# S5 and HGRN mixer, grouped attention and feed-forward layers over 512 tokens

A Trainium2 kernel in Tile, and a series of changes to it. Each change is traced through the code, then its result is given.

Each weight block is loaded by `nc.sync` into `stage`, split by ScalarE and VectorE into float32r parts `hi` and `lo`, and multiplied by `mm3` as three accumulating matmuls into one PSUM bank. In `attention`, `att_proj` writes queries and keys of one group into `out`, applies the rotary tables `self.cs` and `self.sn`, and returns the result, which `att_products` stores in `pairs[hp]["qk"][g]`. `att_scores` forms the scores of group 0 over blocks of consecutive tokens and those of groups 1 and 2 over tokens with the same residue modulo 4, and `att_merge` combines both sides with the values from `att_values`. The strings in `PROG` set most of the order in which the generator chains and the products beside them are traced. Waits between engines and DMAs follow from the tracked tile accesses, and a tile's slot is reused only after all accessors of the earlier tile have finished.

## The inputs

The reference program's inputs, by name, type and shape:

~~~text
x: float32 [1, 512, 1024]
positions: int32 [1, 512]
norm_mix: float32 [2, 1024]
norm_ffn: float32 [2, 1024]
norm_final: float32 [1024]
mix_w_in: float32 [1, 1024, 2560]
mix_w_out: float32 [1, 1024, 1024]
s5_A_re: float32 [1, 32, 64]
s5_A_im: float32 [1, 32, 64]
s5_log_dt: float32 [1, 32]
s5_B_re: float32 [1, 32, 64, 16]
s5_B_im: float32 [1, 32, 64, 16]
s5_C_re: float32 [1, 32, 16, 64]
s5_C_im: float32 [1, 32, 16, 64]
s5_D: float32 [1, 32, 16]
s5_glu_w: float32 [1, 512, 512]
s5_glu_b: float32 [1, 512]
hgrn_gamma: float32 [2, 512]
hgrn_norm: float32 [1, 512]
att_w_qkv: float32 [1, 1024, 4608]
att_w_o: float32 [1, 512, 1024]
ffn_w_in: float32 [2, 1024, 5632]
ffn_conv_w: float32 [2, 3, 5632]
ffn_conv_b: float32 [2, 5632]
ffn_w_out: float32 [2, 2816, 1024]
~~~

## The kernel

This version passes the check below. Parts that the changes do not touch are left out, as marked.

~~~python
import math
from contextlib import ExitStack
import numpy as np
import concourse.bass as bass
import concourse.tile as tile
from concourse import mybir
F32 = mybir.dt.float32
F32R = mybir.dt.float32r
I32 = mybir.dt.int32
AF = mybir.ActivationFunctionType
OP = mybir.AluOpType
D = 1024
T = 512
KD = 8
FF = 2816
NF = FF // 128
EPS = 1e-6
PI = math.pi
INV2PI = 1.0 / (2.0 * PI)
MAGIC = 12582912.0
C1 = 6.28125
C2 = 2.0 * PI - C1
TURN_HI = float(np.float32(INV2PI))
TURN_LO = INV2PI - TURN_HI
TWOPI = 6.283185
NEG = -1e30
BF = mybir.dt.bfloat16
LN2A = 0.693359375
LN2B = math.log(2.0) - LN2A
def _const():
# ... lines 31 to 39 left out
    for l in range(5):
        B = 1 << l
# ... lines 42 to 50 left out
    c["freq"] = np.where(d < 16, freq[d % 8], 0.0)[:, None]
    c["rsgn"] = np.where(d < 8, -1.0, 1.0)[:, None]
    mask = np.ascontiguousarray(c.pop("mask").astype(np.float32))
    off, cols, n = {}, [], 0
    for name, a in c.items():
        off[name] = (n, n + a.shape[1])
        n += a.shape[1]
        cols.append(a)
    return mask, off, np.ascontiguousarray(np.concatenate(cols, 1).astype(np.float32))
MASK, COFF, CONST = _const()
NC1 = COFF["ident"][1]
ORDER = "g0 g1 f0 q0 v v v v q1 f1 g2 q3 f2 g3 f3 q2".split()
MIX = (4, 5), (0, 1), (2, 3, 6, 7)
PTB = 8
ATT_ORDER = "01 02 00 v0 11 12 10 va 21 22 20 31 32 30 vb".split()
PROG = [
    (
        "ah.b...h.....haa.h..aaab....b.b..h..h..aah.hab..bh...h...b.hhb..aah.b.aa.h..hbb.ah.aabb..h.a..a.a..h"
        "h.h.hh.ba.hh...h.h..h....aha"),
    (
        "k..hhhh.k..kkk.hkhh..khkh.kh..hk..k...hkkk..kkkhkk.h..khh.h.h.khkk"),
    (
        "....m.m.s..s......s...mm..ss....s.m.mm....s.m............s.s...m...mm...ss......s.m....m....s.s....m"
        ".m.....s.ms.m......s.s.m..sm.....s.....m...s.....m..........sm...ms.....smsm........s.mmm...s.....s."
        "...m..sm.....m.....s....s.....m.m.mss..s.s..m........s.m....s.....mm........ms..ms...m..s.s........."
        "s.s.s....mm.......m.smm..s...m..s.")]
class Weights:
    def __init__(self, k, ap, unit, first=0):
        self.k, self.ap, self.unit = k, ap, unit
        self.n = ap.shape[1] // unit
        self.per = max(1, 2048 // unit)
        self.loaded = self.used = 0
        self.queue = []
        self.first = first
    def load(self, parts=1):
        k, u, at = self.k, self.unit, self.loaded
        n = 1 if at < self.first else min(self.per, self.n - at)
        stage = k.wst.tile([128, 2048], F32, name="stg")
        self.loaded += n
        self.queue += [stage[:, i * u:i * u + u] for i in range(n)]
        c = n * u // parts
        for p in range(parts):
            k.nc.sync.dma_start(stage[:, c * p:c * p + c], self.ap[:, at * u + c * p:at * u + c * p + c])
            yield
    def split(self, parts=1):
        k, nc, u = self.k, self.k.nc, self.unit
        if not self.queue:
            for _ in self.load():
                pass
        s = self.queue.pop(0)
        hi = k.wsp.tile([128, 1024], F32R, name="whi")
        lo = k.wsp.tile([128, 1024], F32R, name="wlo")
        for p in range(parts):
            c = slice(u * p // parts, u * (p + 1) // parts)
            nc.scalar.activation(hi[:, c], s[:, c], AF.Copy)
            nc.vector.tensor_tensor(lo[:, c], s[:, c], hi[:, c].bitcast(F32), op=OP.subtract)
            yield hi, lo
    def next(self):
        for t in self.split():
            pass
        return t
class Chains:
    def __init__(self):
        self.live = []
    def add(self, chain):
        self.live.append(chain)
    def step(self):
        for c in list(self.live):
            if next(c, self) is self:
                self.live.remove(c)
    def drain(self, kind=None):
        while [c for c in self.live if kind is None or c.__name__ == kind]:
            self.step()
class Kernel:
    def __init__(self, tc, a, out):
        self.tc, self.nc, self.a, self.out = tc, tc.nc, a, out
    def run(self):
        tc, nc = self.tc, self.nc
        with ExitStack() as ctx:
            P = lambda name, bufs=1, **kw: ctx.enter_context(tc.tile_pool(name=name, bufs=bufs, **kw))
# ... lines 131 to 136 left out
            self.cst = self.cp.tile([128, CONST.shape[1]], F32, name="cst")
            for name, (u, v) in COFF.items():
                setattr(self, name, self.cst[:, u:v])
            self.gn = self.cp.tile([128, 5, KD], F32, name="gn")
            self.s5a = self.cp.tile([128, 3, 32], F32, name="s5a")
            warm = self.cp.tile([128, 2], F32, name="warm")
            nc.vector.memset(warm[:, 0:1], 1.0)
            nc.scalar.activation(warm[:, 1:2], warm[:, 0:1], AF.Copy)
            self.big = P("big")
            self.layer0()
# ... lines 147 to 149 left out
    def mm3(self, pt, sh, sl, mh, ml, first, last):
        mm = self.nc.tensor.matmul
        mm(pt, sh, mh, start=first, stop=False)
        mm(pt, sl, mh, start=False, stop=False)
        mm(pt, sh, ml, start=False, stop=last)
    def split(self, hi, lo, x, hi_out=None, lo_out=None):
        nc = self.nc
        nc.scalar.activation(hi, x, AF.Copy)
        nc.vector.tensor_tensor(lo, x, hi.bitcast(F32), op=OP.subtract)
    def accbank(self):
        return self.acc.tile([128, T], F32, name="pt")
    def auxbank(self):
        return self.aux.tile([128, T], F32, name="px")
    def rsqrt(self, y, x, pool, n):
        V = self.nc.vector
        t = pool.tile([128, n], F32, name="rqt")
        i = pool.tile([128, n], I32, name="rqi")
        V.tensor_scalar(i, x.bitcast(I32), -0.5, 1597463007.0, op0=OP.mult, op1=OP.add)
        g = i.bitcast(F32)
        for s in range(3):
            V.scalar_tensor_tensor(t, g, -0.5, g, op0=OP.mult, op1=OP.mult)
            V.tensor_tensor(t, t, x, op=OP.mult)
            V.scalar_tensor_tensor(y, t, 1.5, g, op0=OP.add, op1=OP.mult)
            g = y
    def norm(self, gi, split=True):
        self.ngi, self.nsplit = gi, split
        if split:
            self.xh = self.xp.tile([128, KD, T], F32R, name="xh")
            self.xl = self.xp.tile([128, KD, T], F32R, name="xl")
        else:
            self.hg = self.xp.tile([128, KD, T], F32, name="xh")
        self.ss = [self.xp.tile([128, T], F32, name=f"ss{i}") for i in range(2)]
    def norm_add(self, i, x, first=False, t=slice(0, T)):
        nc = self.nc
        g = self.gn[:, self.ngi, i:i + 1]
        if self.nsplit:
            nc.scalar.activation(self.xh[:, i], x, AF.Copy, scale=g)
            nc.vector.scalar_tensor_tensor(self.xl[:, i], x, g, self.xh[:, i].bitcast(F32), op0=OP.mult, op1=OP.subtract)
        ss = self.ss[i % 2]
        if 1 < i < KD - 1 or t.start == 0 and i == KD - 1:
            self.sq = self.xp.tile([128, T], F32, name=f"sq{i % 2}")
        sq = ss if i < 2 else self.sq
        if i % 2 or first:
            nc.scalar.activation(sq[:, t], x, AF.Square)
        else:
            nc.gpsimd.tensor_tensor(sq, x, x, op=OP.mult)
        if 1 < i < KD - 1:
            (nc.vector if i % 2 or first else nc.gpsimd).tensor_tensor(ss, ss, sq, op=OP.add)
        if i == KD - 2:
            nc.vector.tensor_tensor(ss, ss, self.ss[1], op=OP.add)
        if i == KD - 1:
            self.ss[1] = sq
            if self.nsplit:
                nc.vector.tensor_tensor(self.ss[0], self.ss[0], sq, op=OP.add)
        if not self.nsplit:
            nc.scalar.activation(self.hg[:, i, t], x, AF.Copy, scale=g)
    def rms_cols(self, blocks=(0, 1, 2, 3), bank=None):
        nc, ss = self.nc, self.ss
        u, n = blocks[0], len(blocks)
        pn = (bank or self.auxbank)()
        parts = 1 if self.nsplit else 2
        for i in range(parts):
            for b in blocks:
                x = ss[i][:, 128 * b:128 * b + 128] if b < 4 else ss[i].rearrange("p (i r) -> p r i", r=4)[:, b - 4]
                for q in range(0, 128, 32):
                    nc.tensor.matmul(pn[q:q + 32, b:b + 1], x[:, q:q + 32], self.meanw, start=(i == 0 and b == u), stop=(i == parts - 1 and b == blocks[-1]))
        rc = self.xp.tile([128, 8], F32, name="rc")
        ms = self.xp.tile([128, 8], F32, name="ms")
        r = slice(u, u + n)
        nc.vector.tensor_scalar(ms[:, r], pn[:, r], EPS, None, op0=OP.add)
        self.rsqrt(rc[:, r], ms[:, r], self.xp, n)
        return rc
    def rms_rows(self, rc, copy=True, blocks=(0, 1, 2, 3), bank=None):
        nc = self.nc
        pb = (bank or self.auxbank)()
        for b in blocks:
            nc.tensor.transpose(pb[:, 128 * b:128 * b + 128], rc[:, b:b + 1].to_broadcast([128, 128]), self.ident)
        if not copy:
            return pb
        rs = self.xp.tile([128, T], F32, name="rs")
        nc.scalar.activation(rs, pb, AF.Copy)
        return rs
    def proj(self, w):
        for pt in self.proj_parts(w):
            pass
        return pt
    def proj_parts(self, w):
        xh, xl = self.xh, self.xl
        hi, lo = w.next()
        pt = self.accbank()
        for q in range(KD):
            b = slice(128 * q, 128 * q + 128)
            self.mm3(pt, hi[:, b], lo[:, b], xh[:, q], xl[:, q], q == 0, q == KD - 1)
            if q % 2:
                yield pt
    def turns(self, r, x, tmp):
        V = self.nc.vector
        V.tensor_scalar(tmp, x, INV2PI, MAGIC, op0=OP.mult, op1=OP.add)
        V.tensor_scalar(tmp, tmp, -MAGIC, None, op0=OP.add)
        V.scalar_tensor_tensor(r, tmp, -C1, x, op0=OP.mult, op1=OP.add)
        V.scalar_tensor_tensor(r, tmp, -C2, r, op0=OP.mult, op1=OP.add)
        V.tensor_scalar(tmp, r, TURN_HI, None, op0=OP.mult)
        V.scalar_tensor_tensor(r, r, TURN_LO, tmp, op0=OP.mult, op1=OP.add)
        V.tensor_scalar(r, r, 0.5, -0.5, op0=OP.min, op1=OP.max)
    def frac(self, eng, x, tmp):
        eng.tensor_scalar(tmp, x, MAGIC, -MAGIC, op0=OP.add, op1=OP.add)
        eng.tensor_tensor(x, x, tmp, op=OP.subtract)
    def sincos(self, s, c, r, scale=TWOPI):
        A = self.nc.scalar
        A.activation(s, r, AF.Sin, scale=scale)
        A.activation(c, r, AF.Sin, scale=0.5 * TWOPI)
        A.activation(c, c, AF.Square)
        A.activation(c, c, AF.Copy, scale=-2.0, bias=1.0)
    def exp(self, out, x, pool, n):
        V = self.nc.vector
        t = lambda name, d=F32: pool.tile([128, n], d, name=name)
        k, r, p, e = t("ek"), t("er"), t("ep"), t("ee", I32)
        V.tensor_scalar(r, x, 88.0, -100.0, op0=OP.min, op1=OP.max)
        V.tensor_scalar(k, r, 1.0 / math.log(2.0), MAGIC, op0=OP.mult, op1=OP.add)
# ... lines 269 to 277 left out
    def layer0(self):
        tc, nc, a = self.tc, self.nc, self.a
        with ExitStack() as ctx:
            P = lambda name, bufs=1, **kw: ctx.enter_context(tc.tile_pool(name=name, bufs=bufs, **kw))
            self.w1, self.nb = P("w10"), 5
            self.wk = wk = P("wk0", 2)
            self.dr = P("dr0", 2, space=bass.MemoryType.DRAM)
            x = self.big.tile([128, KD, T], F32, name="H")
# ... lines 286 to 327 left out
            self.u = self.w1.tile([128, 4, T], F32, name="u")
            self.gate = [self.w1.tile([128, T], F32, name=f"gg{h}") for h in range(4)]
            self.v = self.w1.tile([128, 4, T], F32, name="v")
            ch = Chains()
            with tc.tile_pool(name="s50", bufs=2) as self.s5p, tc.tile_pool(name="s51", bufs=1) as self.s51:
# ... lines 333 to 337 left out
                hb = self.w1.tile([128, KD, T], F32, name="hb")
                self.heads, self.s5_busy, self.z, self.s5_done = {}, False, None, []
                self.chains = chains = dict(a=self.s5_chain(0), b=self.s5_chain(1), h=self.hgrn_heads(range(3), hb, self.w1.tile([128, 4, 128], F32, name="attd"), rs))
                self.program(PROG[0], self.products(w, rs), chains, "ab")
            with tc.tile_pool(name="mo", bufs=1) as mo:
                hb = mo.tile([128, KD, T], F32, name="hb")
                chains["k"] = self.hgrn_heads([3], hb, mo.tile([128, 4, 128], F32, name="attd3"), rs)
                self.mh = mo.tile([128, 6, T], F32R, name="mh")
                self.ml = mo.tile([128, 6, T], F32R, name="ml")
# ... lines 347 to 354 left out
    def parts(self, ks):
        i = {k: n for n, k in enumerate((0, 1, 2, 3, 6, 7))}
        return [(self.mo[:, k - 4], self.mo[:, k - 2]) if k in (4, 5) else (self.mh[:, i[k]], self.ml[:, i[k]]) for k in ks]
    def program(self, text, fill, chains, end):
        for c in text:
            next(fill if c == "." else chains[c], None)
        for _ in fill:
            pass
        left = list(end)
        while left:
            left = [c for c in left if next(chains[c], self) is not self]
    def products(self, w, rs):
        nc, vs = self.nc, None
        for what in ORDER:
# ... lines 369 to 382 left out
    def first_mix(self):
        self.z = self.xp.tile([128, KD, T], F32R, name="xh")
        for ft in self.s5_done:
            self.split(self.z[:, ft], self.z[:, 4 + ft], self.u[:, ft])
        while self.heads.get("done", 0) < 2:
            next(self.chains["h"])
        self.mo = self.xp.tile([128, KD, T], F32R, name="xl")
        for g in range(2):
            self.split(self.mo[:, g], self.mo[:, 2 + g], self.gate[g])
        self.h = self.big.tile([128, KD, T], F32, name="H")
        yield from self.mix_out("w_mo0", self.parts(MIX[0]), True)
    def more_products(self):
        yield from self.glu(self.z)
        yield from self.mix_out("w_mo1", self.parts(MIX[1]))
    def hgrn_heads(self, heads, buf, ad, rs):
        self.nc.gpsimd.memset(ad, 0.0)
        for h in heads:
            while f"f{h}" not in self.heads or f"q{h}" not in self.heads:
                yield
            yield from self.hgrn_head(h, self.heads[f"f{h}"], self.heads[f"q{h}"], buf, ad, rs)
            self.heads["done"] = self.heads.get("done", 0) + 1
            yield
    def tmp(self):
        return self.wk.tile([128, T], F32, name="b", bufs=self.nb)
    def hgrn_small(self):
        nc, w1 = self.nc, self.w1
        V = nc.vector
        t = lambda name, *s: w1.tile([128, *s], F32, name=name)
# ... lines 411 to 436 left out
    def hgrn_head(self, h, pf, pq, buf, ad, rs):
# ... lines 438 to 464 left out
        for l in range(9):
            B = 1 << l
# ... lines 467 to 512 left out
        ms, rr = (w1.tile([128, 4], F32, name=n) for n in ("hms", "hrr"))
# ... lines 514 to 528 left out
    def hgrn_inner(self, s1, m, ad):
        nc = self.nc
        V = nc.vector
        V.tensor_tensor(m, s1, self.hmask[:, None, :].to_broadcast([128, 4, 112]), op=OP.mult)
        for l in range(5):
            B = 1 << l
            d = m[:, :, 80:112].rearrange("p c (n two b) -> p c n two b", two=2, b=B)[:, :, :, 1]
            V.tensor_tensor(d, d, m[:, :, 16 * l:16 * l + 16].rearrange("p c (n b) -> p c n b", b=B), op=OP.add)
        for s in range(4):
            r = slice(32 * s, 32 * s + 32)
            nc.scalar.activation(ad[r, :, r], m[r, :, 80:112], AF.Copy)
    def glu(self, z):
        nc = self.nc
        gb = self.w1.tile([128, 4], F32, name="glub")
# ... lines 543 to 580 left out
    def s5_small(self):
        nc, a, w1 = self.nc, self.a, self.s51
        G = 32
        sp = self.s5a
        z = lambda name, *s: [w1.tile([128, *s], F32, name=f"{name}{i}") for i in range(2)]
        self.bb = w1.tile([128, 8, 48], F32, name="bb")
# ... lines 587 to 591 left out
        self.s5D = w1.tile([128, 4], F32, name="s5D")
        nc.scalar.dma_start(self.s5D, a["s5D"])
        are, aim, ldt = sp[:, 0], sp[:, 1], sp[:, 2]
        t = lambda name, *s: w1.tile([128, *s], F32, name=name)
        dt, la, ph, tmp = t("dt", G), t("la", G), t("ph", G), t("tmp", G)
        V = nc.vector
# ... lines 598 to 640 left out
    def s5_in(self, ft, pt, rs):
        nc = self.nc
        ui = self.u[:, ft].rearrange("p (j m) -> p m j", j=8)
        nc.vector.tensor_tensor(ui, pt.rearrange("p (m j) -> p m j", j=8),
                                rs.rearrange("p (m j) -> p m j", j=8), op=OP.mult)
        d = self.dr.tile([8, 128, 64], F32, name="ud")
        nc.scalar.dma_start(d.rearrange("j p m -> p j m"), self.u[:, ft].rearrange("p (j m) -> p j m", j=8))
        U = self.s51.tile([128, 8, 64], F32, name=f"U{ft}")
        nc.scalar.dma_start(U, d.rearrange("j (c g) m -> (j c) g m", g=8))
        self.U.append(U)
    def s5_setup(self, ft):
        nc, a, wk, w1 = self.nc, self.a, self.s5p, self.s51
        gs = slice(8 * ft, 8 * ft + 8)
        V, PL = nc.vector, nc.gpsimd
        t = lambda name, *s, p=wk: p.tile([128, *s], F32, name=name)
        B = lambda ap, s: ap.to_broadcast([128, *s])
# ... lines 657 to 675 left out
        ca, c_t = self.ca[ft % 2], w1.tile([128, 8, 9, 16], F32, name="g2")
# ... lines 677 to 690 left out
        for h in range(2):
            px = self.auxbank()
            for q in range(4):
                nc.tensor.transpose(px[:, 128 * q:128 * q + 128], g1[:, 4 * h + q].rearrange("p j c -> p (j c)"), self.ident)
            nc.scalar.activation(gt[:, 4 * h:4 * h + 4].rearrange("p q n -> p (q n)"), px, AF.Copy)
        yield
        tz = self.tz[ft % 2]
        pv = self.auxbank()[:, 0:256].rearrange("p (q n) -> p q n", q=2)
        for g in range(8):
            for e in range(2):
                nc.tensor.matmul(pv[32 * (g % 4):32 * (g % 4) + 32, g // 4], bb[:, g, 16 - 16 * e:48 - 16 * e],
                                 ca[:, g, 1 - e:9 - e].rearrange("p d c -> p (d c)"), start=(e == 0), stop=(e == 1))
        ts, td = t("ts", 2, 128, p=w1), self.dr.tile([4, 32, 2, 128], F32, name="td")
        nc.scalar.activation(ts, pv, AF.Copy)
        nc.sync.dma_start(td.rearrange("g p q n -> (g p) q n"), ts)
        yield
        for r in range(4):
            nc.sync.dma_start(tz.rearrange("p (q g) n -> p q g n", g=4)[32 * r:32 * r + 32, :, :, 32 * r:128], td[:, :, :, 0:128 - 32 * r].rearrange("g p q n -> p q g n"))
        return gt, ca, tz, cs, sn, dec
    def s5_chain(self, i):
        for ft in (i, i + 2):
            while self.s5_busy:
                yield
            self.s5_busy = True
            tables = yield from self.s5_setup(ft)
            self.s5_busy = False
            yield from self.s5_data(ft, tables)
            yield
    def swap(self, out, x):
        for h in range(2):
            self.nc.scalar.activation(out[64 * h:64 * h + 64], x[64 - 64 * h:128 - 64 * h], AF.Copy)
    def s5_data(self, ft, tables):
        nc = self.nc
        V, PL = nc.vector, nc.gpsimd
        gt, ca, tz, cs, sn, dec = tables
        U = self.U[ft]
        pa = self.auxbank()
        yield
        for g in range(8):
# ... lines 730 to 732 left out
        f = lambda ap: ap.rearrange("p g m -> p (g m)")
        z, t2, zs = self.tmp(), self.tmp(), self.tmp()
        self.swap(t2, pa)
        V.tensor_tensor(z, pa, f(cs), op=OP.mult)
        V.tensor_tensor(t2, t2, f(sn), op=OP.mult)
        V.tensor_tensor(z, z, t2, op=OP.add)
        V.tensor_tensor_scan(zs, f(dec), z, 0.0, op0=OP.mult, op1=OP.add)
        yield
        self.swap(t2, zs)
        X = self.tmp().rearrange("p (g m) -> p g m", g=8)
        PL.memset(X[:, :, 0:1], 0.0)
        z3 = lambda ap: ap.rearrange("p (g m) -> p g m", g=8)[:, :, 0:63]
        V.tensor_tensor(t2, t2, f(sn), op=OP.mult)
        V.tensor_tensor(z, zs, f(cs), op=OP.mult)
        V.tensor_tensor(X[:, :, 1:64], z3(z), z3(t2), op=OP.subtract)
        yield
        py = self.auxbank()
        for g in range(8):
            cx = ca[:, g, 2:10].rearrange("p d c -> p (d c)")
            for y, z in ((tz[:, g], U[:, g]), (cx, X[:, g])):
                for q in range(0, 128, 32):
                    nc.tensor.matmul(py[q:q + 32, 64 * g:64 * g + 64], y[:, q:q + 32], z, start=(y is not cx), stop=(y is cx))
        ys = self.tmp()
        nc.scalar.activation(ys, py, AF.Copy)
        d = self.dr.tile([8, 128, 64], F32, name="yd")
        nc.scalar.dma_start(d.rearrange("i (c g) m -> (i c) (g m)", g=8), ys)
        yb = self.tmp()
        nc.scalar.dma_start(yb.rearrange("p (i m) -> p i m", i=8), d.rearrange("i p m -> p i m"))
        yield
# ... lines 762 to 766 left out
    def ffn(self, layer, gi):
        tc, nc, a, h = self.tc, self.nc, self.a, self.h
        V = nc.vector
        with tc.tile_pool(name="wkf", bufs=2) as self.wk, tc.tile_pool(name="ff1", bufs=1) as p1:
            self.nb = 5
            cw = p1.tile([128, 2 * NF, 4], F32, name="cw")
            nc.scalar.dma_start(cw, a["conv"][:, layer])
            ah = p1.tile([128, NF, T], F32R, name="ah")
            al = p1.tile([128, NF, T], F32R, name="al")
            hus = [p1.tile([128, T + 2], F32, name=f"hu{i}") for i in range(4)]
            for x in hus:
                nc.gpsimd.memset(x[:, 0:2], 0.0)
            w = Weights(self, a[f"w_f{layer}"], 1024)
            ahead = [self.proj(w) for _ in range(3)]
            rs = self.rms_rows(self.rms_cols())
            for j in range(NF):
                half = []
                for s in range(2):
                    f = 2 * j + s
                    x, pt, y = hus[f % 4], ahead.pop(0), self.tmp()
                    if f + 3 < 2 * NF:
                        ahead.append(self.proj(w))
                    V.tensor_tensor(x[:, 2:], pt, rs, op=OP.mult)
                    nc.scalar.activation(y, x[:, 2:], AF.Identity, scale=cw[:, f, 2:3], bias=cw[:, f, 3:4])
                    V.scalar_tensor_tensor(y, x[:, 1:T + 1], cw[:, f, 1:2], y, op0=OP.mult, op1=OP.add)
# ... lines 792 to 794 left out
                V.tensor_tensor(half[0], half[0], half[1], op=OP.mult)
                self.split(ah[:, j], al[:, j], half[0])
            w = Weights(self, a[f"w_g{layer}"], 1024)
            self.norm(gi, layer == 0)
            parts = []
            def block(m, q):
                n = m * NF + q
                if n // 8 == len(parts):
                    parts.append(w.next())
                hi, lo = parts[n // 8]
                b = slice(128 * (n % 8), 128 * (n % 8) + 128)
                return hi[:, b], lo[:, b]
            for m in range(KD if layer == 0 else KD - 1):
                pt = self.accbank()
                for q in range(NF):
                    self.mm3(pt, *block(m, q), ah[:, q], al[:, q], q == 0, q == NF - 1)
                V.tensor_tensor(h[:, m], h[:, m], pt, op=OP.add)
                self.norm_add(m, h[:, m])
# ... lines 813 to 815 left out
            o = self.xp.tile([128, KD, T], F32, name="xl")
            pts = [self.accbank() for _ in range(2)]
            for s in range(2):
                t = slice(256 * s, 256 * s + 256)
                for q in range(NF):
                    self.mm3(pts[s][:, t], *block(m, q), ah[:, q, t], al[:, q, t], q == 0, q == NF - 1)
                V.tensor_tensor(h[:, m, t], h[:, m, t], pts[s][:, t], op=OP.add)
                self.norm_add(m, h[:, m, t], t=t)
                rs = self.rms_rows(self.rms_cols(blocks=(2 * s, 2 * s + 1)), copy=False, blocks=(2 * s, 2 * s + 1))
                for i in range(0, KD, 2):
                    V.tensor_tensor(o[:, i:i + 2, t], self.hg[:, i:i + 2, t], rs[:, None, t].to_broadcast([128, 2, 256]), op=OP.mult)
                    (nc.scalar if i % 4 else nc.sync).dma_start(self.out[:, i:i + 2, t], o[:, i:i + 2, t])
    def attention(self):
        tc, nc, a, h = self.tc, self.nc, self.a, self.h
        with ExitStack() as ctx:
            P = lambda name, bufs=1, **kw: ctx.enter_context(tc.tile_pool(name=name, bufs=bufs, **kw))
            self.p1, self.wk, self.dr = P("at1"), P("at2", 2), P("drat", 2, space=bass.MemoryType.DRAM)
            p1, self.nb = self.p1, 1
            self.rope_tables()
            self.mask = p1.tile([128, 3, 128], F32, name="mask")
            nc.scalar.dma_start(self.mask, a["mask"])
            self.oh = p1.tile([128, 4, T], F32R, name="oh")
            self.ol = p1.tile([128, 4, T], F32R, name="ol")
            self.swap = p1.tile([128, 2, T], F32, name="swap")
            nc.gpsimd.memset(self.swap, 0.0)
            self.att_queue, self.att_pairs = [], []
            chains = dict(s=self.att_score_chain(), m=self.att_merge_chain())
            self.program(PROG[2], self.att_products(chains), chains, "sm")
            self.norm(3)
            for m in self.att_out(Weights(self, a["w_ob"], 1024), 2, 2):
                self.norm_add(m, h[:, m])
    def att_products(self, chains):
        w, pairs = Weights(self, self.a["w_qkv"], 1024), {}
        self.merged, self.projected, self.values = 0, 0, {}
        for what in ATT_ORDER:
# ... lines 851 to 854 left out
            if hp not in pairs:
                pairs[hp] = dict(mx=self.wk.tile([128, 2, 4], F32, name="mx"), st=self.wk.tile([128, 3, 4, 4], F32, name="st"), p={}, qk={}, done=0)
                self.att_pairs.append((hp, pairs[hp]))
            while self.projected - sum(p["done"] for p in pairs.values()) > 2:
                for c in "sm":
                    next(chains[c])
            pairs[hp]["qk"][g] = yield from self.att_proj(g, w)
            self.projected += 1
            if g != 1:
                self.att_queue.append((hp, g // 2, pairs[hp]))
        while self.merged < 2:
            for c in "sm":
                next(chains[c], None)
        yield from self.att_out(Weights(self, self.a["w_oa"], 1024), 0, 2)
    def att_score_chain(self):
        for n in range(8):
            while not self.att_queue or self.att_queue[0][0] > self.merged + 1:
                yield
            hp, side, pair = self.att_queue.pop(0)
            yield from self.att_scores(side, pair)
            pair["done"] += 1 + side
    def att_merge_chain(self):
        for n in range(4):
            while not self.att_pairs or self.att_pairs[0][1]["done"] < 3:
                yield
            yield from self.att_merge(*self.att_pairs.pop(0))
            self.merged += 1
            yield
# ... lines 883 to 886 left out
            if m % per == 0:
                hi, lo = w.next()
            pt = self.accbank()
            for q in range(n):
                c = 128 * ((m % per) * n + q)
                b = slice(c, c + 128)
                self.mm3(pt, hi[:, b], lo[:, b], self.oh[:, k0 + q], self.ol[:, k0 + q], q == 0, q == n - 1)
            nc.vector.tensor_tensor(h[:, m], h[:, m], pt, op=OP.add)
            yield m
    def rope_tables(self):
        nc, t = self.nc, lambda n: self.p1.tile([128, T], F32, name=n)
        x, y = (self.wk.tile([128, 2, T], F32, name="qkT", bufs=3) for _ in range(2))
        pi, pf, ang, tmp, self.sn, self.cs = x[:, 0].bitcast(I32), x[:, 1], y[:, 0], y[:, 1], t("rsn"), t("rcs")
        nc.scalar.dma_start(pi, self.a["pos"].partition_broadcast(128))
        nc.vector.tensor_copy(pf, pi)
        nc.vector.tensor_scalar(ang, pf, self.freq, None, op0=OP.mult)
        self.turns(ang, ang, tmp)
        self.sincos(self.sn, self.cs, ang)
        self.rc = None
    def rope_scale(self):
        nc = self.nc
        self.rc = self.rms_cols(range(8))
        rs = self.rms_rows(self.rc)
        nc.vector.tensor_tensor(self.cs, self.cs, rs, op=OP.mult)
        nc.vector.scalar_tensor_tensor(self.sn, self.sn, self.rsgn, rs, op0=OP.mult, op1=OP.mult)
    def token_block(self, g, x, q, b):
        return x[:, q, 128 * b:128 * b + 128] if g == 0 else x[:, q].rearrange("p (i r) -> p r i", r=4)[:, b]
    def att_values(self, w, what):
        g = int(what != "v0")
        pj = [self.accbank() for _ in range(4)]
        for u in range(KD // 2):
            hi, lo = w.next()
            for b in range(4):
                for j in range(2):
                    q, s = 2 * u + j, slice(T * j, T * j + T)
                    self.mm3(pj[b], self.token_block(g, self.xh, q, b), self.token_block(g, self.xl, q, b),
                             hi[:, s], lo[:, s], q == 0, q == KD - 1)
                yield
        v = self.p1.tile([128, 4, T], F32, name=what)
        for b in range(4):
            c = 4 * g + b
            if b % 2:
                self.nc.vector.tensor_scalar(v[:, b], pj[b], self.rc[:, c:c + 1], None, op0=OP.mult)
            else:
                self.nc.scalar.activation(v[:, b], pj[b], AF.Copy, scale=self.rc[:, c:c + 1])
        self.values[what] = v
    def att_value(self, hp, g):
        v = self.values.get("v0" if g == 0 else "v" + "ab"[hp // 2])
        c = 128 * hp if g == 0 else 256 * (g - 1) + 128 * (hp % 2)
        return v if v is None else v[:, :, c:c + 128]
    def att_proj(self, g, w):
        nc, wk = self.nc, self.wk
        out, sw = wk.tile([128, 2, T], F32, name="qkT", bufs=3), self.swap
        for i in range(2):
            for n, pt in enumerate(self.proj_parts(w)):
                if n == 2 and self.rc is None:
                    self.rope_scale()
                yield
            nc.scalar.activation(out[:, i], pt, AF.Copy)
        for e in range(2):
            for x in range(2):
                a, b = 64 * e + 8 * x, 64 * e + 8 - 8 * x
                nc.sync.dma_start(sw[a:a + 8], out[b:b + 8])
        B = lambda x: x[:, None, :].to_broadcast([128, 2, T])
        nc.gpsimd.tensor_tensor(sw, sw, B(self.sn), op=OP.mult)
        nc.vector.tensor_tensor(out, out, B(self.cs), op=OP.mult)
        nc.vector.tensor_tensor(out, out, sw, op=OP.add)
        return out
    def att_scores(self, side, pair):
        nc, wk = self.nc, self.wk
        V, A, mm = nc.vector, nc.scalar, nc.tensor.matmul
        mx, st, qk = pair["mx"], pair["st"], pair["qk"]
        k = 2 * side
        rows = [slice(64 * e, 64 * e + 64) for e in range(2)]
        p = [wk.tile([128, 4, 256], F32, name=f"p{side}", bufs=4) for e in range(2)]
        mask = self.mask[:, side:side + 2].rearrange("p a b -> p (a b)")
        for i in range(2):
            sc = [self.auxbank().rearrange("p (b n) -> p b n", b=2) for e in range(2)]
            for j in range(2):
                b = 2 * i + j
                c = 128 if side == 0 and b == 0 else 0
                for g in range(side, 2 * side + 1):
                    for h in (slice(0, 64), slice(64, 128)):
                        for e, r in enumerate(rows):
                            if side == 0:
                                mm(sc[e][h, j, c:], qk[0][r, 0, 128 * b:128 * b + 128][:, h], qk[0][r, 1, 128 * b - 128 + c:128 * b + 128], start=True, stop=True)
                            else:
                                x = qk[g].rearrange("p a (i r) -> p a r i", r=4)
                                mm(sc[e][h, j, 128 * g - 128:128 * g], x[r, 0, b, h], x[r, 1, b], start=True, stop=True)
            for e in range(2):
                for j in range(2):
                    b = 2 * i + j
                    c = 128 if side == 0 and b == 0 else 0
                    V.tensor_tensor_reduce(p[e][:, b, c:], sc[e][:, j, c:], mask[:, c:], 1.0, NEG, OP.add, OP.max, accum_out=mx[:, e, b:b + 1])
                V.tensor_scalar(st[:, k, 2 * i:2 * i + 2, e], mx[:, e, 2 * i:2 * i + 2], -0.125, None, op0=OP.mult)
                for j in range(2):
                    b = 2 * i + j
                    c = 128 if side == 0 and b == 0 else 0
                    A.activation(p[e][:, b, c:], p[e][:, b, c:], AF.Exp, scale=0.125, bias=st[:, k, b, e:e + 1], accum_out=st[:, k, b, 2 + e:3 + e])
            if i == 0:
                yield
        for e in range(2):
            pair["p"][side, e] = p[e]
        yield
    def att_turn(self, pair, side, e, pT):
        nc, p = self.nc, pair["p"][side, e]
        blocks = [(b, j) for b in range(4) for j in range(2) if side or b or j]
        for i in range(0, len(blocks), 4):
            part = blocks[i:i + 4]
            px, o = self.auxbank(), self.wk.tile([128, T], F32, name="pT", bufs=PTB)
            for n, (b, j) in enumerate(part):
                nc.tensor.transpose(px[:, 128 * n:128 * n + 128], p[:, b, 128 * j:128 * j + 128], self.ident)
                pT[side, e, b, j] = o[:, 128 * n:128 * n + 128]
            n = 128 * len(part)
            if i:
                nc.vector.tensor_copy(o[:, :n], px[:, :n])
            else:
                nc.scalar.activation(o[:, :n], px[:, :n], AF.Copy)
    def att_weights(self, st):
        nc, wk = self.nc, self.wk
        V = nc.vector
        M, ee, wt = (wk.tile([128, *n], F32, name=x) for x, n in (("gM", (4, 2)), ("gee", (2, 4, 2)), ("wt", (2, 2, 4))))
        nm, dn = st[:, 0:2, :, 0:2], st[:, 0:2, :, 2:4]
        two = lambda x: x[:, None].to_broadcast([128, 2, 4, 2])
        V.tensor_tensor(M, nm[:, 0], nm[:, 1], op=OP.min)
        V.tensor_tensor(ee, two(M), nm, op=OP.subtract)
        fe = ee.rearrange("p s b e -> p (s b e)")
        nc.scalar.activation(fe, fe, AF.Exp)
        pd = wk.tile([128, 2, 4, 2], F32, name="gpd")
        V.tensor_tensor(pd, ee, dn, op=OP.mult)
        V.tensor_tensor(M, pd[:, 0], pd[:, 1], op=OP.add)
        V.reciprocal(M, M)
        V.tensor_tensor(wt.rearrange("p s e b -> p s b e"), ee, two(M), op=OP.mult)
        px, ws, W = self.auxbank(), wk.tile([16, 128], F32, name="ws"), wk.tile([128, 2, T], F32, name="wrow", bufs=1)
        nc.tensor.transpose(px[0:16, 0:128], wt.rearrange("p s e b -> p (s e b)"), self.ident)
        nc.scalar.activation(ws, px[0:16, 0:128], AF.Copy)
        d = self.dr.tile([16, 128], F32, name="wd")
        nc.sync.dma_start(d, ws)
        for e in range(2):
            nc.sync.dma_start(W[64 * e:64 * e + 64], d.rearrange("(s e b) p -> e s (b p)", s=2, e=2)[e].partition_broadcast(64))
        return W
    def att_merge(self, hp, pair):
        nc, st = self.nc, pair["st"]
        V, mm = nc.vector, nc.tensor.matmul
        dc = self.dr.tile([T, 4], F32, name="dc")
        nc.sync.dma_start(dc.rearrange("(i r) n -> i r n", r=4), st[:, 2])
# ... lines 1033 to 1037 left out
        W = self.att_weights(st)
# ... lines 1039 to 1044 left out
        vs = [self.att_value(hp, g) for g in range(3)]
        on, oc = self.auxbank(), self.auxbank()
        for b in range(4):
            hc = slice(128 * b, 128 * b + 128)
            todo = [(on, 0, j, vs[0][:, b - 1 + j]) for j in range(2) if b or j] + [(oc, 1, j, vs[1 + j][:, b]) for j in range(2)]
            for po, side, j, v in todo:
                for e in range(2):
                    s = slice(64 * e, 64 * e + 64)
                    mm(po[s, hc], v[:, s], pT[side, e, b, j], start=(j == 0 or side == 0 and b == 0), stop=(j == 1))
            if b % 2:
                yield
        ot, o2 = (self.wk.tile([128, T], F32, name=n, bufs=1) for n in ("ot", "o2"))
# ... lines 1057 to 1061 left out
def _blocks(W, ms, ks=None):
    W = np.asarray(W)
    out = []
    for m in ms:
        for k in (ks if ks is not None else range(W.shape[0] // 128)):
            out.append(W[128 * k:128 * k + 128, 128 * m:128 * m + 128])
    return np.concatenate(out, 1)
def _pack(inp):
# ... lines 1070 to 1074 left out
    W = f("mix_w_in")[0]
# ... lines 1076 to 1093 left out
    A = f("s5_A_re")[0], f("s5_A_im")[0], np.repeat(f("s5_log_dt")[0][:, None], 64, 1)
# ... lines 1095 to 1118 left out
def kernel(**inputs):
    import concourse.bacc as bacc
    from concourse.bass_utils import run_bass_kernel_spmd
    nc = bacc.Bacc("TRN2", target_bir_lowering=False, num_devices=1, dynamic_dma_scratch_size=1024)
    arrays = _pack(inputs)
    a = {n: nc.dram_tensor(n, x.shape, mybir.dt.from_np(x.dtype), kind="ExternalInput").ap() for n, x in arrays.items()}
    out = nc.dram_tensor("out", (128, KD, T), F32, kind="ExternalOutput").ap()
    with tile.TileContext(nc) as tc:
        Kernel(tc, a, out).run()
    r = run_bass_kernel_spmd(nc, [arrays], core_ids=[0])
    return np.ascontiguousarray(r.results[0]["out"].transpose(2, 1, 0).reshape(1, T, D))
~~~

## The check

Each version is built for the chip and then run in the instruction-level simulator with its race detector on. The run must end, and the outputs must be finite and agree with the reference within bounds. A version can fail by a data race (a PSUM bank conflict among them), a semaphore race, a deadlock, NaN or inf, wrong values, a read of memory that it has not written, or a refusal by the build. The simulator fills memory that was never written with NaN and refuses most reads of bytes that still belong to an earlier tile. Tile gives a tile its slot at its first write; tiles of one tag take their slots in the order in which the code first writes them, while other ready work may be reordered; a deadlock over slots is found when the kernel is built.

## Change 1, to the kernel above

~~~diff
--- before.py
+++ after.py
@@ -942,7 +942,8 @@
                 if n == 2 and self.rc is None:
                     self.rope_scale()
                 yield
-            nc.scalar.activation(out[:, i], pt, AF.Copy)
+            nc.scalar.activation(out[:, i] if g == 0 else out[:, i].rearrange("p (r i) -> p r i", r=4),
+                                 pt if g == 0 else pt.rearrange("p (i r) -> p r i", r=4), AF.Copy)
         for e in range(2):
             for x in range(2):
                 a, b = 64 * e + 8 * x, 64 * e + 8 - 8 * x
~~~

The copy of `pt` into `out` in `att_proj` now writes columns residue-major for every g other than 0. Two things are to be checked: whether the columns of `self.cs` and `self.sn` belong to the same tokens as those of `out` for g > 0, and whether the `(i r)` view of `qk[g]` in `att_scores` picks the tokens of residue b.

`pt` takes its columns from the moving operand `xh[:, q]`, so its column t is token t. For g = 1 and 2 the new copy puts token 4i + r into column 128r + i of `out`. The DMAs into `sw` move partitions only, so `sw` has that order too. `rope_scale` multiplies `self.cs` and `self.sn` by `rs`, whose column t is the norm factor of token t, and no line permutes either table. Column 1 of `out`, which is token 4, is therefore multiplied by the factors of token 1. Only columns 0 and 511 agree.

`att_scores` views `qk[g]` as `"p a (i r) -> p a r i"`, so `x[r, 1, b]` takes columns 4i + b. For b = 0 and i = 1 that is column 4, which now holds token 16. `token_block` gives row 1 of `vs[1 + j][:, 0]` token 4. This is a second fault, met after the first because the rotary products act on `out` before any score reads it. Groups 1 and 2 get wrong scores, which then weight the wrong tokens' values.

Verdict: it gives wrong values.

Result: the version gave wrong values.

~~~text
output 0 (1, 512, 1024): relative error 2.832e-01 (under 2e-2 is asked for); farthest at (0, 226, 763): 16.608177185058594 for 1.8475210666656494
~~~

## Change 2, to the kernel above

~~~diff
--- before.py
+++ after.py
@@ -971,7 +971,7 @@
                             if side == 0:
                                 mm(sc[e][h, j, c:], qk[0][r, 0, 128 * b:128 * b + 128][:, h], qk[0][r, 1, 128 * b - 128 + c:128 * b + 128], start=True, stop=True)
                             else:
-                                x = qk[g].rearrange("p a (i r) -> p a r i", r=4)
+                                x = qk[g].rearrange("p a (r i) -> p a r i", r=4)
                                 mm(sc[e][h, j, 128 * g - 128:128 * g], x[r, 0, b, h], x[r, 1, b], start=True, stop=True)
             for e in range(2):
                 for j in range(2):
~~~

The view of `qk[g]` that `att_scores` uses for groups 1 and 2 now splits the columns as `(r i)` instead of `(i r)`. Two things are to be checked: whether `att_proj` stores the columns of `out` in the order this view assumes, and whether the key columns of the scores name the same tokens as the rows of `vs[1 + j][:, b]` in `att_merge`.

`att_proj` fills the tile with `nc.scalar.activation(out[:, i], pt, AF.Copy)`. The columns of `pt` come from the moving operand `xh[:, q]` in its own order, so column t of `out` is token t, and the rotary products keep that order. The new view `"p a (r i) -> p a r i"` makes `x[r, 0, b, h]` and `x[r, 1, b]` take columns 128b + i. Block b therefore holds tokens 128b to 128b + 127 and no longer the tokens of residue b.

The values of groups 1 and 2 are built through `token_block`, which splits `(i r)` for g other than 0, so row i of `vs[1 + j][:, b]` is token 4i + b. For b = 1 and i = 5 the key is token 133 and the value row is token 21. The two orders meet only at tokens 0 and 511. The query rows are misread as well: `dc.rearrange("(i r) n -> i r n", r=4)` files row i of block b under token 4i + b. The weights of one set of tokens are applied to the values of another.

Verdict: it gives wrong values.

Result: the version gave wrong values.

~~~text
output 0 (1, 512, 1024): relative error 2.723e-01 (under 2e-2 is asked for); farthest at (0, 297, 300): -5.500941753387451 for 7.515334606170654
~~~

## Change 3, to the kernel above

~~~diff
--- before.py
+++ after.py
@@ -1017,7 +1017,7 @@
         V.tensor_tensor(M, pd[:, 0], pd[:, 1], op=OP.add)
         V.reciprocal(M, M)
         V.tensor_tensor(wt.rearrange("p s e b -> p s b e"), ee, two(M), op=OP.mult)
-        px, ws, W = self.auxbank(), wk.tile([16, 128], F32, name="ws"), wk.tile([128, 2, T], F32, name="wrow", bufs=1)
+        px, ws, W = self.auxbank(), wk.tile([16, 128], F32, name="ws", bufs=1), wk.tile([128, 2, T], F32, name="wrow", bufs=1)
         nc.tensor.transpose(px[0:16, 0:128], wt.rearrange("p s e b -> p (s e b)"), self.ident)
         nc.scalar.activation(ws, px[0:16, 0:128], AF.Copy)
         d = self.dr.tile([16, 128], F32, name="wd")
~~~

The tile `ws` in `att_weights` is given one slot in its pool instead of two. Two things are to be checked: whether a later merge's write of `ws` is held until the earlier `nc.sync.dma_start(d, ws)` has read it, and whether that release of `ws` depends on no work that must itself wait for the later `ws` tile.

`ws` has two accessors, both in `att_weights`: `nc.scalar.activation(ws, px[0:16, 0:128], AF.Copy)` writes it and `nc.sync.dma_start(d, ws)` reads it. Its one slot comes free when both have finished. For the DMA that means the full semaphore count, and the Trainium skill's page "DMA: Bandwidth & Descriptors" states that only the full 16 means that all data has landed. There are four merges, so each of the three later activations waits for the DMA before it.

`att_weights` contains no `yield`, and `att_merge_chain` exhausts one `att_merge` before it pops the next pair. The DMA of merge n needs `ws` of merge n. The two loads of `W` in merge n − 2 need the one `wrow` slot and so the readers of `W` in merge n − 3. All of these precede the `px` transpose and the `ws` activation of merge n + 1 in the code. The wait keeps that `px` bank longer and may hold ScalarE work queued behind the activation, but what it waits for is earlier work, so no circle closes.

Verdict: it passes the check.

Result: the version passed the check.
